# A change to a kernel

A Trainium2 kernel in raw Bass. Each change is traced through the code before it is run; then its result is given, and at the end why.

## The inputs

From the reference program:

~~~python
D_MODEL = 1024
BATCH = 1
SEQ = 256
DEPTH = 2
GRID_W = 64
CTX_LEN = 256
N_MIXERS = 2
HEAD_DIM = 64
N_HEADS = D_MODEL // HEAD_DIM
A_KV_HEADS = 4
A_GROUPS = N_HEADS // A_KV_HEADS
A_WINDOW = 128
A_BLOCK = 128
A_INNER = N_HEADS * HEAD_DIM
A_KV_DIM = A_KV_HEADS * HEAD_DIM
A_IN_DIM = 2 * A_INNER + 2 * A_KV_DIM
B_KH_MAX = 8
B_KW = 16
B_QW = 16
B_REG_W = 2 * B_KW
B_INNER = N_HEADS * HEAD_DIM
B_IN_DIM = 4 * B_INNER
ROPE_BASE = 10000.0
LN_EPS = 1e-5
NEG_INF = -1e30
DEEPNORM_ALPHA = (2.0 * DEPTH) ** 0.25
DEEPNORM_BETA = (8.0 * DEPTH) ** -0.25
N_LAYERS_A = (DEPTH + 1) // 2
N_LAYERS_B = DEPTH // 2
DEPTH_2 = 1
D_MIX = D_MODEL
D_ATTN = D_MIX // 2
N_HEADS_2 = D_ATTN // HEAD_DIM
D_CONV = D_MIX - D_ATTN
D_IN = 3 * D_ATTN + 2 * D_CONV
CONV_WIDTH = 31
DILATED_BRANCHES = ((128, 1), (512, 4), (2048, 16))
ATTN_BLOCK = 128
N_GROUPS = 4
EXPERTS_PER_GROUP = 8
N_EXPERTS = N_GROUPS * EXPERTS_PER_GROUP
TOP_K_INNER = 2
D_EXPERT = D_MODEL // 2
MOE_BLOCK = 256
def setup_inputs(seed=0):
    out = dict(first_inputs(seed))
    for name, value in second_inputs(seed + 1).items():
        if name != "x":
            out[name + "_2"] = value
    return out
def setup_inputs(seed=0):
    import zlib
    import numpy as np
    out = dict(_drawn_inputs(seed))
    spreads = {}
    factors = {'b_ada': 8.0,
     'a_sink': 8.0,
     'b_rel_bias': 4.073,
     'b_mod_2': 5.274,
     'g_norm1_2': 8.0,
     'conv_b_2': 6.868,
     'conv_ln_g_2': 8.0,
     'conv_ln_b_2': 8.0,
     'g_norm2_2': 4.923,
     'b_router_group_2': 8.0,
     'b_router_expert_2': 8.0}
    for name, (base, spread) in spreads.items():
        noise = np.random.default_rng([zlib.crc32(name.encode()), seed]).standard_normal(out[name].shape)
        drawn = base * np.exp(spread * noise) if base else spread * noise
        out[name] = __import__('jax').numpy.asarray(drawn.astype(out[name].dtype))
    for name, factor in factors.items():
        out[name] = (out[name] * factor).astype(out[name].dtype)
    return out
~~~

## The kernel

This version passes the check below. Parts that the changes do not touch are left out, as marked.

~~~python
from contextlib import ExitStack
import numpy as np
import concourse.bass as bass
from concourse import mybir
F32 = mybir.dt.float32
I32 = mybir.dt.int32
ACT = mybir.ActivationFunctionType
ALU = mybir.AluOpType
AX = mybir.AxisListType
P = 128
D = 1024
KT = D // P
S = 256
C = 256
T = S + C
NH = 16
HD = 64
KVH = 4
GRID_W = 64
KW = 16
REL_W, REL_H = 2 * KW - 1, 15
PADW = 2 * GRID_W - 1
BROWS = 6
NH2 = 8
CONV_W = 31
NG, EPG = 4, 8
NE = NG * EPG
# ... lines 28 to 36 left out
    at, n = {}, 0
# ... lines 38 to 40 left out
        at[name] = (n, n + w)
        n += w
    return at, n
def constants():
    at, n = const_layout()
# ... lines 46 to 68 left out
    mult = np.where(d >= 0, (d <= 128) * 1.0 + (d % 4 == 0) + (d % 16 == 0), 0.0)
# ... lines 70 to 72 left out
    first = np.clip(qc - KW // 2, 0, GRID_W - KW)
    put("col", np.where((kc >= first) & (kc < first + KW), 0.0, -BIG)[:, ::-1])
    put("slot", np.tile(np.arange(CAP), (P, 1)))
    put("desc", np.tile(NE - np.arange(NE), (P, 1)))
# ... lines 77 to 88 left out
    for stage, src, l, columns in (
            ("ada0", "w_ada", 0, range(4)), ("a_in", "a_w_in", 0, range(3)),
            ("ada0", "w_ada", 0, (4, 5)),
            ("a_in", "a_w_in", 0, (3, 4)),
            ("ada1", "w_ada", 1, range(4)), ("a_out", "a_w_out", 0, range(2)), ("ada1", "w_ada", 1, (4, 5)),
            ("b_in", "b_w_in", 0, range(8)),
# ... lines 95 to 135 left out
def build(nc, IN, consts_dram, relpad, out):
    CA, CN = const_layout()
    with ExitStack() as ctx:
        def sb(name, shape, dt=F32):
            return ctx.enter_context(nc.sbuf_tensor(name, shape, dt))
        def sem(name):
            return ctx.enter_context(nc.semaphore(name))
# ... lines 143 to 145 left out
        H = sb("H", [P, KT, T])
        U = sb("U", [P, KT * T])
        Q = sb("Q", [P, KT * T])
        G = sb("G", [P, KT * T])
# ... lines 150 to 152 left out
        bias = sb("bias", [P, 4, BROWS * GRID_W])
# ... lines 154 to 157 left out
        mod2 = sb("mod2", [P, 48])
        gain = sb("gain", [P, 2, KT])
# ... lines 160 to 162 left out
        peak = sb("peak", [1, 1], I32)
        peakf = sb("peakf", [P, 1])
        ps = ctx.enter_context(nc.psum_tensor("ps", [P, 8, 512], F32))
        def cs(name):
            return cst[:, CA[name][0]:CA[name][1]]
# ... lines 168 to 173 left out
        ident, meanm, before = cs("ident"), cs("mean"), cs("before")
        eps_ln, eps_rms = cs("eps")[:, 0:1], cs("eps")[:, 1:2]
# ... lines 176 to 189 left out
        sq = Q[:, :].rearrange("p (j t) -> p j t", j=KT)
# ... lines 191 to 197 left out
        qcols = G[:, 6 * T:6 * T + 2 * KT].rearrange("p (m c) -> p m c", c=2)
        mixT = U[:, 0:2048].rearrange("p (j t) -> p j t", j=KT)
# ... lines 200 to 203 left out
        sigb = K[:, 3072:4096].rearrange("p (j t) -> p j t", j=4)
        GLU_W = CONV_W - 1 + S
        glu = G[:, 0:4 * GLU_W].rearrange("p (j t) -> p j t", j=4)
# ... lines 207 to 213 stand in the diff
        wpick = flat[:, 2 * P:4 * P].rearrange("p (t s) -> p t s", t=2)
        wpickT = flat[:, 4 * P:6 * P]
        xg = prob[:, 0, :].rearrange("p (j s) -> p j s", j=KT)
# ... lines 217 to 224 left out
        def modrow(stage, c):
            if c < EARLY.get(stage, 0):
                return rows_beside[stage][:, c]
            return rows_after[:, c % 2, :]
# ... lines 229 to 231 left out
        wr = flat[:, 6 * P:6 * P + KT * 36].rearrange("p (j n) -> p j n", j=KT)
        rbias = flat[:, 9 * P:9 * P + 36]
        keysel = H[:, 0, S:S + 2 * NE].rearrange("p (t e) -> p t e", t=2)
        wsel = H[:, 0, S + 2 * NE:S + 4 * NE].rearrange("p (t e) -> p t e", t=2)
        ones = H[:, 0, S + P:S + 2 * P]
        gfin = H[:, 1:5, S:2 * S]
        foldw = H[:, 5, S:S + P]
# ... lines 239 to 244 stand in the diff
        rel_in, rel_out, rel_zero = sem("rel_in"), sem("rel_out"), sem("rel_zero")
        full = [sem(f"full{i}") for i in range(SLOTS)]
        pe_vec, vec_ok = sem("pe_vec"), sem("vec_ok")
        pe_x, x_ok = sem("pe_x"), sem("x_ok")
        sil_ok = sem("sil_ok")
        st = {n: sem(n + "_done") for n in ("ada0", "a_in", "a_out", "ada1", "b_in", "b_out", "mod_a", "c_in",
                                            "c_out", "mod_b")}
        tk = {(n, e): sem(f"{n}_taken_{e}") for n in ("a_in", "b_in", "c_in") for e in ("act", "dve")}
        tk.update({(n, "dve"): sem(f"{n}_taken_dve") for n in ("a_out", "b_out", "c_out")})
        mod_ok, u_ok = sem("mod_ok"), sem("u_ok")
        raw_ok, hsum_ok, sqsum_ok, sqsum0_ok = sem("raw_ok"), sem("hsum_ok"), sem("sqsum_ok"), sem("sqsum0_ok")
        qcol_ok, qrest_ok = sem("qcol_ok"), sem("qrest_ok")
        rot_done, rope_ok, swap_ok = sem("rot_done"), sem("rope_ok"), sem("swap_ok")
        dve_step, over_step = sem("dve_step"), sem("over_step")
        at = {n: sem(f"at_{n}") for n in ("scores", "max", "exp", "prob", "turned", "copied", "pv", "o")}
        past = {}
# ... lines 261 to 263 left out
        bias_in, bias_ok, bias_used = [sem(f"bias_in{i}") for i in range(4)], sem("bias_ok"), sem("bias_used")
        nm = {}
        for N in ("lna", "lnb", "rms1", "lnc", "rms2"):
            for n in ("mean", "cent", "sq", "var", "std", "out"):
                if N[:2] == "ln" or n not in ("mean", "cent"):
                    nm[N, n] = sem(f"{N}_{n}")
        conv_ok, zero_ok = sem("conv_ok"), sem("zero_ok")
        rt_in, logits, h2r_turn, h2r_ok = sem("rt_in"), sem("logits"), sem("h2r_turn"), sem("h2r_ok")
        gsub, gexp, tdif, texp, sel_ok, ranks = (sem(n) for n in ("gsub", "gexp", "tdif", "texp", "sel_ok", "ranks"))
        peak_ok, pick_ok, wpick_ok = sem("peak_ok"), sem("pick_ok"), sem("wpick_ok")
        wturn, wturn_ok = sem("wturn"), sem("wturn_ok")
        gath, xg_act, xg_dve = sem("gath"), sem("xg_act"), sem("xg_dve")
        gate_done, up_done, down_done = sem("gate_done"), sem("up_done"), sem("down_done")
# ... lines 277 to 284 stand in the diff
        sil_zero = sem("sil_zero")
        extra_in = sem("extra_in")
        scaled = sem("scaled")
        scat, acc_ok = sem("scat"), sem("acc_ok")
        orow_dve, orow_act, out_done = sem("orow_dve"), sem("orow_act"), sem("out_done")
        acc2_ok, ones_ok = sem("acc2_ok"), sem("ones_ok")
        UN = {L: units(L) for L in "abc"}
# ... lines 292 to 303 left out
        def chunk(n, c):
            second, first = isinstance(n, int) and n == 1, isinstance(n, int) and n == 0
# ... lines 306 to 313 left out
        def _(sp):
            def load_bias(heads):
                sp.wait_ge(rel_out, 16)
                sp.wait_ge(at["max"], past["a", "max"] + len(UN["a"]))
                for h in heads:
                    if h >= 4:
                        sp.wait_ge(bias_used, 2 * (h // 2 - 1))
                    for half in range(2):
                        first = (h * REL_H + BROWS - 1 - half) * PADW
                        src = bass.AP(relpad.tensor, first, [[1, GRID_W], [PADW, BROWS], [1, GRID_W]])
# ... lines 324 to 326 left out
            sp.dma_start(cst[:, 0:CF], consts_dram[:, 0:CF]).then_inc(cst_in, 16)
            for n, (stage, src, l, c) in enumerate(PLAN):
# ... lines 329 to 332 left out
                if n >= SLOTS:
                    was = PLAN[n - SLOTS][0]
                    sp.wait_ge(st[was], used[was][PLACE[was].index(n - SLOTS)])
                w = IN[src][l, :, c * COLS:(c + 1) * COLS].rearrange("(k p) n -> p k n", p=P)
                sp.dma_start(slot(n), w).then_inc(full[n % SLOTS], 16)
                if n in (0, 1):
                    rows = IN[("x", "ctx")[n]][0].rearrange("(t p) f -> p t f", p=P)
                    sp.dma_start(xrows[:, 2 * n:2 * n + 2, :], rows).then_inc(x_in[n], 16)
                if n == 4:
                    sp.dma_start(flat[:, 0:CN - CR], consts_dram[:, CR:CN]).then_inc(table_in, 16)
                    sp.dma_start(cst[:, CF:CR], consts_dram[:, CF:CR]).then_inc(table_in, 16)
            wg, wu, wd = (IN[f"w_exp_{n}_2"][0] for n in ("gate", "up", "down"))
            def load_pair(n, e, free):
                for i, w in enumerate((wg, wu, wd)):
                    for x in range(2):
                        view, landed, _ = chunk(n, 2 * i + x)
                        free(2 * i + x)
                        sp.dma_start(view.rearrange("p k n -> p (k n)"),
                                     w[bass.ds(e + x, 1)].rearrange("e (p k) n -> p (e k n)", p=P)
                                     ).then_inc(landed, 16)
            def after_plan(c):
                stage = PLAN[len(PLAN) - SLOTS + c][0]
# ... lines 355 to 361 stand in the diff
                load_pair(n, pair * 2, lambda c: sp.wait_ge((gate_done, up_done, down_done)[c // 2], n))
            load_pair(2, 4, lambda c: sp.wait_ge(*((up_done, 1), (down_done, 1), (down_done, 1),
                                                   (up_done, 2), (down_done, 2), (down_done, 2))[c]))
            with sp.Fori(3, LATE) as pair:
                stream(pair, pair)
            for x in range(2):
                view, here, _ = chunk(LATE, x)
                sp.wait_ge(gate_done, LATE)
                sp.dma_start(view.rearrange("p k n -> p (k n)"), wg[2 * LATE + x].rearrange("(p k) n -> p (k n)", p=P)
                             ).then_inc(here, 16)
            for i, w, free, rest in ((1, wu, up_done, late_up), (2, wd, down_done, late_down)):
                sp.wait_ge(free, LATE)
                for half in range(2):
                    for x in range(2):
                        view, here, _ = chunk(LATE, 2 * i + x)
                        k = view.shape[1] // 2
                        src = w[2 * LATE + x].rearrange("(p k) n -> p k n", p=P)
                        sp.dma_start(view[:, half * k:(half + 1) * k, :].rearrange("p k n -> p (k n)"),
                                     src[:, half * k:(half + 1) * k, :].rearrange("p k n -> p (k n)")
                                     ).then_inc((here, rest)[half], 16)
            sp.wait_ge(peak_ok, 1)
# ... lines 383 to 412 left out
                    pool.tensor_tensor(tile, tile, cs("col").unsqueeze(1).broadcast_to([P, BROWS, GRID_W]),
                                       ALU.add).then_inc(bias_ok, 1)
# ... lines 415 to 425 left out
            pool.tensor_scalar(foldw, ones, cs("fold")[:, 2:3], None, ALU.mult).then_inc(ones_ok, 1)
        @block.tensor
        def _(pe):
            mm, tr = nc.tensor.matmul, nc.tensor.transpose
# ... lines 430 to 442 left out
            def turn_rows(half):
                pe.wait_ge(x_in[half], 16)
# ... lines 445 to 460 left out
            def fold(stage, c, v0, nv, bank):
                pe.wait_ge(row_ok, CHUNKS[stage] + c + 1)
                row = modrow(stage, c)
                for m in range(4):
                    col = (S if stage != "ada0" and c < 4 else 0) + (4 * c + m) * nv
# ... lines 466 to 471 stand in the diff
                    stream(stage, c, banks[c % 2])
                    if c != chunks[0]:
                        fold(stage, c - 1, v0, nv, to)
                fold(stage, chunks[-1], v0, nv, to)
# ... lines 476 to 528 left out
            def rotate(i):
                if 1 <= i <= 10:
# ... lines 531 to 536 left out
                    src = qT[:, r, 0:S] if r < 8 else kTa[:, r - 8, 0:S]
# ... lines 538 to 541 left out
            def attention(L, q_of, k_of, v_of, stage, v0, nv):
# ... lines 543 to 557 left out
                for n, (p, kind, qb, kts) in enumerate(un):
# ... lines 559 to 569 left out
                    if n >= 2:
                        pe.wait_ge(at["o"], past[L, "o"] + n - 1)
                    for i, kt in enumerate(kts):
                        if i % 2 == 0:
                            pe.wait_ge(at["copied"], past[L, "copied"] + halves(un, n) + i // 2 + 1)
# ... lines 575 to 578 left out
                    last.then_inc(at["pv"], 1)
            def half(h):
# ... lines 581 to 584 left out
            def k_a(h, kts):
                kv = h // (NH // KVH)
                src = kTa if kv % 2 == h % 2 else kSa
                return src[half(h), kv // 2, kts[0] * P:(kts[-1] + 1) * P]
            def v_a(h, kt):
                kv = h // (NH // KVH)
                return va[:, kt, kv * HD:(kv + 1) * HD]
            pe.wait_ge(rope_ok, 10)
            pe.wait_ge(swap_ok, 2)
# ... lines 594 to 600 stand in the diff
                        landed(n)
                    if m >= 4 and ks[0] == 0:
                        pe.wait_ge(tk[stage, "dve"], m - 3)
                    for k in ks:
                        last = mm(ps[:, m % 4, 0:width], slot(n)[:, k, (m % 4) * P:(m % 4 + 1) * P], src[:, k, 0:width],
                                  start=(k == 0), stop=(k == KT - 1))
                    if k == KT - 1:
                        last.then_inc(st[stage], 1)
                if late < KT:
                    for m in range(4):
                        part(m, range(late))
                    pe.wait_ge(nm["lnc", "out"], 4)
                    for m in range(4):
# ... lines 614 to 619 stand in the diff
                    last = mm(ps[:, bank, 0:width], mat, src[:, j, 0:width], start=(j == 0), stop=(j == n - 1))
                last.then_inc(done, 1)
            def norm_stats(N, src, width, before, gates):
                feature_sum(4, meanm, H, KT, width, before, nm[N, "mean"])
                stage, v0, nv = gates
# ... lines 625 to 629 left out
            pe.wait_ge(at["o"], past["a", "o"] + len(UN["a"]) - 1)
            modulation("ada1", range(2, 4), 0, 2, (4, 5), 6)
            pe.wait_ge(at["o"], past["a", "o"] + len(UN["a"]))
            out_proj("a_out", oT, T)
            pe.wait_ge(mod_ok, 3)
            def raw_q(m, ks):
# ... lines 636 to 638 left out
                if m < 4:
                    pe.wait_ge(tk["a_out", "dve"], 5 + m)
                else:
                    pe.wait_ge(tk["b_in", "dve"], m - 3)
# ... lines 643 to 672 left out
            pe.wait_ge(tk["b_in", "act"], sum(j[4] == "act" for j in JOBS["b_in"]))
            pe.wait_ge(mod_ok, 4)
# ... lines 675 to 677 left out
            pe.wait_ge(at["o"], past["b", "o"] + len(UN["b"]) - 1)
            modulation("mod_a", range(2, 4), 2, 1, (4, 5), 6)
            pe.wait_ge(at["o"], past["b", "o"] + len(UN["b"]))
            out_proj("b_out", oT, S)
            pe.wait_ge(mod_ok, 5)
# ... lines 683 to 685 left out
            pe.wait_ge(tk["c_in", "act"], sum(j[4] == "act" for j in JOBS["c_in"]))
            pe.wait_ge(tk["c_in", "dve"], 4)
            pe.wait_ge(mod_ok, 6)
# ... lines 689 to 691 left out
            pe.wait_ge(at["o"], past["c", "o"] + len(UN["c"]) - 1)
            stream("mod_b", 3, 5)
            pe.wait_ge(conv_ok, 4)
            feature_sum(4, meanm, convo, 4, S, conv_ok, nm["lnc", "mean"])
            stream("mod_b", 4, 3)
            pe.wait_ge(mod_ok, 7)
            fold("mod_b", 3, 2, 1, 6)
            feature_sum(2, meanm, csq, 4, S, nm["lnc", "sq"], nm["lnc", "var"])
# ... lines 700 to 741 stand in the diff
                    for t in range(2):
                        last = mm(ps[:, j // 4, (j % 4) * P:(j % 4 + 1) * P], h2rows[:, t, j * P:(j + 1) * P],
                                  pick[:, t, :], start=(t == 0), stop=(t == 1))
                    if j % 4 == 3:
                        last.then_inc(gath, 1)
            def scatter(n, blocks=range(4)):
                pe.wait_ge(wturn_ok, n + 1)
                for i in blocks:
# ... lines 750 to 752 left out
                    mm(ps[:, ACC_BANK[i], :], wpickT[:, t * P:(t + 1) * P], yrows[:, c * 512:(c + 1) * 512],
                       start=True, stop=True).then_inc(scat, 1)
            def experts(r, pair, first=False, final=False):
                n = r * PAIRS + pair
# ... lines 757 to 763 stand in the diff
                for i, done in enumerate((gate_done, up_done)):
                    for x in range(2):
                        pe.wait_ge(*chunk(n, 2 * i + x)[1:])
                    for k in range(KT):
                        if late and i == 1 and k == KT // 2:
# ... lines 769 to 785 left out
                elif not first:
                    pe.wait_ge(xg_act, n + 2)
                    scatter(n - 1)
                for x in range(2):
                    pe.wait_ge(*chunk(n, 4 + x)[1:])
                pe.wait_ge(hidT_ok, n + 1)
                pe.wait_ge(wpick_ok, n + 1)
                for t in range(2):
                    last = tr(ps[:, 4, t * P:(t + 1) * P], wpick[:, t, :], ident)
                last.then_inc(wturn, 1)
                for k in range(4):
                    if late and k == 2:
                        pe.wait_ge(late_down, 32)
                    for c in range(2):
                        for x in range(2):
                            last = mm(ps[x * CAP:(x + 1) * CAP, 5 + c, :], hidT[:, k, x * CAP:(x + 1) * CAP],
                                      chunk(n, 4 + x)[0][:, k, c * 512:(c + 1) * 512], start=(k == 0), stop=(k == 3))
                        if k == 3:
                            last.then_inc((down_half, down_done)[c], 1)
                if final:
                    pe.wait_ge(acc_ok, n * 4)
                    scatter(n)
            def all_pairs(r):
                gather(r * PAIRS)
                experts(r, 0, first=True)
                if r == 0:
                    experts(r, 1)
                with pe.Fori(1 if r else 2, PAIRS - 1) as pair:
# ... lines 814 to 819 stand in the diff
            with ExitStack() as passes:
                for r in range(1, PASSES):
                    passes.enter_context(pe.If(most > CAP * r))
# ... lines 823 to 825 left out
        def _(act):
            a = nc.scalar.activation
            row = 0
            for name, n in VEC:
                src = IN[name]
# ... lines 831 to 835 left out
            act.dma_start(crows, IN["conv_w_2"][0]).then_inc(taps_in, 16)
            act.dma_start(sink[:, :], IN["a_sink"].broadcast_to([P, NH])).then_inc(sink_in, 16)
# ... lines 838 to 841 left out
            def mod_rows(stage, chunks, banks):
                for c in chunks:
# ... lines 844 to 846 left out
                    row = modrow(stage, c)
                    src = ps[:, banks[c % len(banks)], :]
                    if len(row.shape) == 3:
                        src = src.rearrange("p (i t) -> p i t", i=2)
# ... lines 851 to 867 left out
            def attention(L, stage):
                un = UN[L]
                def exps(n):
# ... lines 871 to 875 left out
                    for x in range(2):
                        last = a(prob[:, n % AHEAD, x * T:x * T + w], ps[:, 2 * (n % 2) + x, 0:w], ACT.Exp,
                                 bias=s[:, 1, x:x + 1], accum_out=None if L == "c" else s[:, 2, x:x + 1])
# ... lines 879 to 901 left out
            def root(N, bank, width, eps, scale=1.0):
                act.wait_ge(nm[N, "var"], 1)
                a(rstd[:, 0:width], ps[:, bank, 0:width], ACT.Sqrt, bias=eps, scale=scale).then_inc(nm[N, "std"], 1)
# ... lines 905 to 943 left out
            g_fin = IN["g_final_2"]
            act.dma_start(gfin, bass.AP(g_fin.tensor, g_fin.offset, [[0, P], [S, 4], [1, S]])).then_inc(rt_in, 16)
            act.dma_start(wr[:, :, 0:NG], IN["w_router_group_2"][0].rearrange("(k p) n -> p k n", p=P)
# ... lines 947 to 952 stand in the diff
            norm_stats("lnb", "mod_a", S)
            squares("rms1", H, sq2, KT, S, nm["lnb", "out"])
            root("rms1", 4, S, eps_rms)
            def rms_out(N, base, dst, gain_of, shift_of):
                for j in range(KT):
                    act.wait_ge(scaled, base + j + 1)
                    if shift_of:
                        ins = a(dst[:, j, 0:S], dst[:, j, 0:S], ACT.Identity, scale=gain_of(j), bias=shift_of(j))
                    else:
                        ins = a(dst[:, j, 0:S], dst[:, j, 0:S], ACT.Copy, scale=gain_of(j))
                    ins.then_inc(nm[N, "out"], 1)
# ... lines 964 to 974 left out
            act.wait_ge(at["o"], past["c", "o"] + len(UN["c"]))
            act.dma_start(brow, IN["b_mod_2"][0:1, 5 * D:6 * D]).then_inc(rt_in, 16)
            mod_rows("mod_b", (3,), (3, 5))
            squares("lnc", convo, csq, 4, S, nm["lnc", "cent"])
            mod_rows("mod_b", (4,), (3, 5))
            root("lnc", 2, S, eps_rms, scale=float(D // HID))
            mod_rows("mod_b", (5,), (3, 5))
            for j in range(4):
# ... lines 983 to 1012 stand in the diff
                a(sgl, ps[:, 2, :], ACT.Silu).then_inc(sg_ok, 1)
                if not final:
                    take_gather(n + 1)
                act.wait_ge(hid_turn, n + 1)
                a(hidT[:, :, :], ps[:, 4, :], ACT.Copy).then_inc(hidT_ok, 1)
                act.wait_ge(wturn, n + 1)
                a(wpickT, ps[:, 4, 0:2 * P], ACT.Copy).then_inc(wturn_ok, 1)
# ... lines 1020 to 1025 left out
            act.wait_ge(peak_ok, 1)
# ... lines 1027 to 1033 left out
            for i in range(4):
                c, t = i // 2, i % 2
                act.wait_ge(acc_ok, 4 * PAIRS - 3 + i)
                half = slice(c * 512, (c + 1) * 512)
# ... lines 1038 to 1046 left out
        def _(dve):
            v = nc.vector
            steps = [0]
            def step(ins):
                steps[0] += 1
                ins.then_inc(dve_step, 1)
            def settle():
                dve.wait_ge(dve_step, steps[0])
# ... lines 1055 to 1063 left out
            for i in range(2 * KT):
                half, j = i // KT, i % KT
# ... lines 1066 to 1084 left out
            def take_columns(l, c0, c1):
                bank, off = ((7, 4)[c0 > 0], 0) if l == 0 else ((6, 7)[c0 > 0], S if c0 == 0 else 0)
# ... lines 1087 to 1121 left out
            def attention(L, prepare):
# ... lines 1123 to 1157 left out
                def take_out(n):
                    p, kind, qb, _ = un[n]
                    dve.wait_ge(at["pv"], past[L, "pv"] + n + 1)
                    src = ps[:, 6 + n % 2, 0:P]
# ... lines 1162 to 1210 left out
            def residual(stage, l, parts, after=None):
                dve.wait_ge(mod_ok, 2 * l + 2)
                for m in range(KT):
# ... lines 1214 to 1216 left out
                    for i, (c0, c1) in enumerate(parts):
                        ins = v.scalar_tensor_tensor(H[:, m, c0:c1], ps[:, m % 4, c0:c1], mod[:, l, 16 + m, i:i + 1],
# ... lines 1219 to 1230 left out
            def invert(N, w):
                dve.wait_ge(nm[N, "std"], 1)
                step(v.reciprocal(rstd[:, 0:w], rstd[:, 0:w]))
                settle()
            def scale_all(dst, src, w):
                for j in range(KT):
                    v.tensor_tensor(dst[:, j, 0:w], src[:, j, 0:w], rstd[:, 0:w], ALU.mult).then_inc(scaled, 1)
# ... lines 1238 to 1294 left out
            for i, (kind, m, _, _, eng) in enumerate(jobs):
                if eng == "dve" and kind != "q":
                    dve.wait_ge(st["b_in"], i + 1)
                    dst = kTb[:, m, :] if kind == "k" else vb[:, m[1], m[0] * 512:(m[0] + 1) * 512]
# ... lines 1299 to 1337 left out
            for k in range(1, CONV_W):
                for j in range(4):
                    dve.wait_ge(dve_step, base + 4 * (k - 1) + j + 1)
                    ins = v.scalar_tensor_tensor(convo[:, j, :], glu[:, j, k:k + S], conv_taps[:, j, k:k + 1],
# ... lines 1342 to 1344 left out
                    else:
                        ins.then_inc(conv_ok, 1)
            attention("c", bias_c)
            take_mod2(CHUNKS["mod_b"] + 3, S, 24, 36, 6)
            dve.wait_ge(nm["lnc", "mean"], 1)
# ... lines 1350 to 1352 left out
            for j in range(4):
                v.tensor_tensor(convo[:, j, :], convo[:, j, :], probT[:, 0:S], ALU.subtract
                                ).then_inc(nm["lnc", "cent"], 1)
            dve.wait_ge(nm["lnc", "std"], 1)
            step(v.reciprocal(rstd[:, 0:S], rstd[:, 0:S]))
            settle()
            for j in range(4):
                v.tensor_tensor(convo[:, j, :], convo[:, j, :], rstd[:, 0:S], ALU.mult).then_inc(acc2_ok, 1)
# ... lines 1361 to 1373 stand in the diff
                return route[:, i, 0:8].rearrange("p (t g) -> p t g", t=2)
            def r2(i, a=0):
                return route[:, i, a:a + 2]
            def bc(x, n):
                return x.unsqueeze(2).broadcast_to([P, 2, n])
            def do(ins):
# ... lines 1380 to 1403 stand in the diff
            do(v.tensor_reduce(r2(10), rr(3), AX.X, ALU.max))
            first_max(rr(13), rr(9), rr(3), r2(10), NE, cs("desc"))
# ... lines 1406 to 1428 stand in the diff
                                cs("slot").unsqueeze(1).unsqueeze(1).broadcast_to([P, 2, 2, CAP]), ALU.is_equal
                                ).then_inc(pick_ok, 1)
            def weigh(n, pair):
                dve.wait_ge(pick_ok, n + 1)
                v.tensor_tensor(wpick.rearrange("p t (e s) -> p t e s", e=2),
                                pick.rearrange("p t (e s) -> p t e s", e=2),
                                wsel[:, :, bass.ds(pair * 2, 2)].unsqueeze(3).broadcast_to([P, 2, 2, CAP]), ALU.mult
# ... lines 1436 to 1442 stand in the diff
                    y = yacc[:, i % 2, (i // 2) * 512:(i // 2 + 1) * 512]
                    v.tensor_tensor(y, ps[:, b, :], y, ALU.add).then_inc(acc_ok, 1)
            def experts(r, pair, first=False, final=False):
# ... lines 1446 to 1451 stand in the diff
                    choose(n + 1, pair + 1)
                dve.wait_ge(up_done, n + 1)
                dve.wait_ge(sg_ok, n + 1)
# ... lines 1455 to 1460 left out
                for c, done in enumerate((down_half, down_done)):
                    dve.wait_ge(done, n + 1)
                    v.tensor_tensor(yrows[:, c * 512:(c + 1) * 512], ps[:, 5 + c, :],
                                    gate_row[:, c * 512:(c + 1) * 512], ALU.mult).then_inc(yr_ok, 1)
                if final:
# ... lines 1466 to 1478 stand in the diff
            with ExitStack() as passes:
                for r in range(1, PASSES):
                    passes.enter_context(dve.If(most > CAP * r))
                    do_over(v.tensor_scalar(keysel[:, :, :], keysel[:, :, :], -1.0 * CAP, None, ALU.add))
# ... lines 1483 to 1486 left out
            v.tensor_tensor(fin[:, 4:6], fin[:, 0:2], fin[:, 2:4], ALU.add).then_inc(sum_ok, 1)
# ... lines 1488 to 1491 left out
            v.reciprocal(fin[:, 6:8], fin[:, 4:6]).then_inc(inv_ok, 1)
# ... lines 1493 to 1500 left out
def kernel(**inputs):
# ... lines 1502 to 1513 left out
    relpad = nc.dram_tensor("relpad", (NH * REL_H, PADW), _mybir.dt.float32, kind="Internal").ap()
# ... lines 1515 to 1518 left out
~~~

## The check

Each version is built for the chip and then run in the instruction-level simulator with its race detector on. The run must end, and the outputs must be finite and agree with the reference within bounds. A version can fail by a data race, a semaphore race, a deadlock, NaN or inf, wrong values, a read of memory that it has not written, or a refusal by the build. The simulator fills memory that was never written with NaN and refuses most reads of bytes that still belong to an earlier tile.

## Change 1, to the kernel above

~~~diff
--- before.py
+++ after.py
@@ -207,7 +207,7 @@
         convo = G[:, 2048:3072].rearrange("p (j t) -> p j t", j=4)
         csq = G[:, 3072:4096].rearrange("p (j t) -> p j t", j=4)
         sq2 = Q[:, 0:2048].rearrange("p (j t) -> p j t", j=KT)
-        h2T = Q[:, 2048:4096].rearrange("p (j t) -> p j t", j=KT)
+        ssum = Q[:, 2048:2048 + S]
         yacc = U[:, 0:2048].rearrange("p (t f) -> p t f", t=2)
         h2rows = U[:, 2048:4096].rearrange("p (t f) -> p t f", t=2)
         pick = flat[:, 0:2 * P].rearrange("p (t s) -> p t s", t=2)
@@ -239,6 +239,13 @@
         gate_row = cst[:, CA["dist"][0]:CA["dist"][0] + D]
         brow = gate_row[0:1, :]
         LATE = PAIRS - 1
+        perm = H[:, 6, S:S + 5 * KT].rearrange("p (r j) -> p r j", r=5)
+        shift_p, gain_p = perm[:, 3, :], perm[:, 4, :]
+        NL = NG + NE
+        wsum, rb = H[:, 7, S:S + NL], H[:, 7, S + NL:S + 2 * NL]
+        lgt = H[:, 7, S + 2 * NL:S + 4 * NL].rearrange("p (t e) -> p t e", t=2)
+        rcol = H[:, 7, S + 4 * NL:S + 4 * NL + 4].rearrange("p (r t) -> p r t", r=2)
+        TURN = (6, 7, 4, 3)
         table_in = sem("table_in")
         cst_in, vec_in, sink_in = sem("cst_in"), sem("vec_in"), sem("sink_in")
         x_in, taps_in, taps_ok = [sem("x_in"), sem("ctx_in")], sem("taps_in"), sem("taps_ok")
@@ -277,8 +284,9 @@
         sg_ok, hid_ok, hid_turn, hidT_ok = sem("sg_ok"), sem("hid_ok"), sem("hid_turn"), sem("hidT_ok")
         down_half, yr_ok = sem("down_half"), sem("yr_ok")
         late_up, late_down = sem("late_up"), sem("late_down")
-        spread_ok, gate_ok = sem("spread_ok"), sem("gate_ok")
-        h_turn, h_row = sem("h_turn"), sem("h_row")
+        spread_ok, gate_ok, h_row = sem("spread_ok"), sem("gate_ok"), sem("h_row")
+        wr_ok, wsum_done, rb_ok, ssum_ok, rcol_ok, total = (sem(n) for n in (
+            "wr_ok", "wsum_done", "rb_ok", "ssum_ok", "rcol_ok", "total"))
         sq_ok, sum_ok, root_ok, inv_ok, z_ok = (sem(n) for n in ("sq_ok", "sum_ok", "root_ok", "inv_ok", "z_ok"))
         row_ok, col_done = sem("row_ok"), sem("col_done")
         CHUNKS = {"ada0": 0, "ada1": 6, "mod_a": 12, "mod_b": 18}
@@ -355,7 +363,7 @@
                 sp.wait_ge(st[stage], used[stage][PLACE[stage].index(len(PLAN) - SLOTS + c)])
             load_pair(0, 0, after_plan)
             def after_first(c):
-                sp.wait_ge(*((at["o"], past["c", "o"] + len(UN["c"])), (nm["lnc", "out"], 4), (h2r_ok, 4),
+                sp.wait_ge(*((at["o"], past["c", "o"] + len(UN["c"])), (nm["lnc", "out"], 4), (nm["rms2", "var"], 1),
                              (gate_done, 1), (gate_done, 1), (up_done, 1))[c])
             load_pair(1, 2, after_first)
             def stream(n, pair):
@@ -466,6 +474,13 @@
                     part = row[:, m // 2, (m % 2) * P:(m % 2 + 1) * P] if len(row.shape) == 3 else row[:, m * P:(m + 1) * P]
                     last = mm(ps[:, bank, col:col + nv], part,
                               cs("fold")[:, v0:v0 + nv], start=True, stop=True)
+                if stage == "mod_b":
+                    half = (c % 2) * HD
+                    strided = row.rearrange("p (n j) -> p j n", j=KT)
+                    for j in range(KT):
+                        col = S + 32 + KT * (c // 2) + j
+                        last = mm(ps[half:half + HD, bank, col:col + 1], strided[:, j, :], cs("fold")[:, v0:v0 + 1],
+                                  start=True, stop=True)
                 last.then_inc(col_done, 1)
             def modulation(stage, chunks, v0, nv, banks, to):
                 for c in chunks:
@@ -594,7 +609,7 @@
             pe.wait_ge(tk["a_in", "dve"], 4)
             pe.wait_ge(tk["a_in", "act"], 18)
             attention("a", q_a, k_a, v_a, "ada1", 0, 2)
-            def out_proj(stage, src, width, late=KT):
+            def out_proj(stage, src, width, late=KT, after=None):
                 def part(m, ks):
                     n = PLACE[stage][m // 4]
                     if m % 4 == 0:
@@ -614,6 +629,8 @@
                         part(m, range(late, KT))
                 for m in range(4 if late < KT else 0, KT):
                     part(m, range(KT))
+                    if after:
+                        after(m)
             def feature_sum(bank, mat, src, n, width, ready, done):
                 for j in range(n):
                     pe.wait_ge(ready, j + 1)
@@ -700,42 +717,61 @@
             stream("mod_b", 5, 5)
             pe.wait_ge(at["o"], past["c", "o"] + len(UN["c"]))
             pe.wait_ge(nm["lnc", "std"], 1)
-            out_proj("c_out", mixT, S, late=4)
-            feature_sum(4, meanm, sq2, KT, S, nm["rms2", "sq"], nm["rms2", "var"])
-            pe.wait_ge(rt_in, 96)
+            def token_logits(k):
+                pe.wait_ge(tk["c_out", "dve"], k + 1)
+                for t in range(2):
+                    last = mm(ps[:, 5, t * 64:t * 64 + NL], H[:, k, t * P:(t + 1) * P], wr[:, k, :],
+                              start=(k == 0), stop=(k == KT - 1))
+                if k == KT - 1:
+                    last.then_inc(logits, 1)
+            def turn_h(b):
+                t, f0 = b % 2, (b // 2) * 4
+                pe.wait_ge(tk["c_out", "dve"], f0 + 4)
+                for f in range(4):
+                    last = tr(ps[:, TURN[b], f * P:(f + 1) * P], H[:, f0 + f, t * P:(t + 1) * P], ident)
+                last.then_inc(h2r_turn, 1)
+            def beside_c(m):
+                if m == 4:
+                    pe.wait_ge(wr_ok, 1)
+                    pe.wait_ge(ones_ok, 2)
+                    mm(ps[:, 4, 0:NL], ones, wsum, start=True, stop=True).then_inc(wsum_done, 1)
+                    token_logits(0)
+                    token_logits(1)
+                if m == 5:
+                    token_logits(2)
+                    token_logits(3)
+                    turn_h(0)
+                    turn_h(1)
+                if m >= 6:
+                    token_logits(m - 2)
+            out_proj("c_out", mixT, S, late=4, after=beside_c)
+            token_logits(KT - 2)
+            pe.wait_ge(ssum_ok, KT - 2)
             for t in range(2):
-                for k in range(KT):
-                    if t == 0:
-                        pe.wait_ge(nm["rms2", "out"], k + 1)
-                    last = mm(ps[:, 0, t * 64:t * 64 + 36], h2T[:, k, t * P:(t + 1) * P], wr[:, k, :],
-                              start=(k == 0), stop=(k == KT - 1))
-            last.then_inc(logits, 1)
-            for b in range(4):
-                t, f0 = b // 2, (b % 2) * 4
-                for f in range(4):
-                    last = tr(ps[:, 1 + b, f * P:(f + 1) * P], h2T[:, f0 + f, t * P:(t + 1) * P], ident)
-                last.then_inc(h2r_turn, 1)
-            pe.wait_ge(ones_ok, 2)
-            pe.wait_ge(mod_ok, 8)
+                mm(ps[:, 5, 384 + t:385 + t], ssum[:, t * P:(t + 1) * P], ones[:, 0:1], start=True, stop=False)
+            token_logits(KT - 1)
+            pe.wait_ge(nm["rms2", "sq"], KT)
+            for t in range(2):
+                last = mm(ps[:, 5, 384 + t:385 + t], sq2[:, KT - 1, t * P:(t + 1) * P], ones[:, 0:1],
+                          start=False, stop=True)
+            last.then_inc(nm["rms2", "var"], 1)
+            pe.wait_ge(rb_ok, 1)
+            turn_h(2)
+            turn_h(3)
             for i, c in enumerate((4, 5)):
                 pe.wait_ge(row_ok, CHUNKS["mod_b"] + c + 1)
-                mm(ps[:, 7 - i, :], foldw, modrow("mod_b", c), start=True, stop=False)
-                mm(ps[:, 7 - i, :], ones[0:1, :], brow[:, i * 512:(i + 1) * 512], start=False, stop=True
+                mm(ps[:, 1 + i, :], foldw, modrow("mod_b", c), start=True, stop=False)
+                mm(ps[:, 1 + i, :], ones[0:1, :], brow[:, i * 512:(i + 1) * 512], start=False, stop=True
                    ).then_inc(spread_ok, 1)
-            for b in range(4):
-                t, f0 = b // 2, (b % 2) * 4
-                pe.wait_ge(h2r_ok, b + 1)
-                for f in range(4):
-                    last = tr(ps[:, 1 + b, f * P:(f + 1) * P], H[:, f0 + f, t * P:(t + 1) * P], ident)
-                last.then_inc(h_turn, 1)
             sel = route[:, 14, :].rearrange("p (t e) -> p t e", t=2)
             pe.wait_ge(sel_ok, 1)
             pe.wait_ge(ones_ok, 1)
             mm(ps[:, 5, 0:NE], before, sel[:, 0, :], start=True, stop=True)
-            mm(ps[:, 5, NE:2 * NE], ones, sel[:, 0, :], start=True, stop=False)
-            mm(ps[:, 5, NE:2 * NE], before, sel[:, 1, :], start=False, stop=True)
-            mm(ps[:, 5, 64:64 + NE], ones, sel[:, 0, :], start=True, stop=False)
-            mm(ps[:, 5, 64:64 + NE], ones, sel[:, 1, :], start=False, stop=True).then_inc(ranks, 1)
+            mm(ps[:, 5, NE:2 * NE], before, sel[:, 1, :], start=True, stop=False)
+            mm(ps[:, 5, NE:2 * NE], ones, sel[:, 0, :], start=False, stop=True).then_inc(ranks, 1)
+            def totals():
+                mm(ps[:, 5, 64:64 + NE], ones, sel[:, 0, :], start=True, stop=False)
+                mm(ps[:, 5, 64:64 + NE], ones, sel[:, 1, :], start=False, stop=True).then_inc(total, 1)
             def gather(n):
                 pe.wait_ge(pick_ok, n + 1)
                 for j in range(KT):
@@ -757,7 +793,10 @@
                 pe.wait_ge(xg_act, n + 1)
                 pe.wait_ge(xg_dve, n + 1)
                 if first and r == 0:
+                    totals()
                     pe.wait_ge(h_row, 4)
+                    pe.wait_ge(gate_ok, 2)
+                    pe.wait_ge(peak_ok, 1)
                 if not first:
                     pe.wait_ge(acc_ok, (n - 1) * 4)
                 late = final and r == 0
@@ -814,6 +853,7 @@
                     experts(r, pair)
                 experts(r, PAIRS - 1, final=True)
             pe.wait_ge(h2r_ok, 4)
+            pe.wait_ge(gate_ok, 1)
             all_pairs(0)
             pe.wait_ge(peak_ok, 1)
             most = pe.value_load(peak[:, :], min_val=0, max_val=S)
@@ -947,6 +987,8 @@
                           ).then_inc(rt_in, 16)
             act.dma_start(wr[:, :, NG:NG + NE], IN["w_router_expert_2"][0].rearrange("(k p) n -> p k n", p=P)
                           ).then_inc(rt_in, 16)
+            for i, src in enumerate((IN["b_mod_2"][0, 3 * D:4 * D], IN["b_mod_2"][0, 4 * D:5 * D], IN["g_norm2_2"][0])):
+                act.dma_start(perm[:, i, :], src.rearrange("(p j) -> p j", p=P)).then_inc(rt_in, 16)
             act.dma_start(rbias[:, 0:NG], IN["b_router_group_2"].broadcast_to([P, NG])).then_inc(rt_in, 16)
             act.dma_start(rbias[:, NG:NG + NE], IN["b_router_expert_2"].broadcast_to([P, NE])).then_inc(rt_in, 16)
             mod_rows("mod_a", range(2, 4), (4, 5))
@@ -983,30 +1025,33 @@
                 act.wait_ge(acc2_ok, j + 1)
                 a(mixT[:, 4 + j, :], convo[:, j, :], ACT.Silu, scale=vc("conv_ln_g_2", j),
                   bias=vc("conv_ln_b_2", j)).then_inc(nm["lnc", "out"], 1)
+            a(qcols[:, 0, 0:1], eps_rms, ACT.Sqrt)
             squares("rms2", H, sq2, KT, S, tk["c_out", "dve"])
-            root("rms2", 4, S, eps_rms)
-            rms_out("rms2", 2 * KT, h2T, lambda j: gain[:, 1, j:j + 1], lambda j: mod2[:, 24 + j:25 + j])
-            def take_rows(b):
+            act.wait_ge(nm["rms2", "var"], 1)
+            a(rcol[:, 0, :], ps[:, 5, 384:386], ACT.Sqrt, bias=eps_rms, scale=1.0 / D).then_inc(nm["rms2", "std"], 1)
+            act.wait_ge(rcol_ok, 1)
+            for b in range(4):
+                t, half = b % 2, b // 2
                 act.wait_ge(h2r_turn, b + 1)
-                dst = h2rows[:, b // 2, :].rearrange("q (j p) -> q j p", j=KT)[:, :, (b % 2) * 64:(b % 2 + 1) * 64]
-                a(dst, ps[:, 1 + b, :].rearrange("q (p j) -> q j p", j=KT), ACT.Copy).then_inc(h2r_ok, 1)
-            take_rows(0)
-            take_rows(1)
+                dst = h2rows[:, t, :].rearrange("q (j p) -> q j p", j=KT)[:, :, half * 64:(half + 1) * 64]
+                a(dst, ps[:, TURN[b], :].rearrange("q (p j) -> q j p", j=KT), ACT.Copy, scale=rcol[:, 1, t:t + 1]
+                  ).then_inc(h2r_ok, 1)
             act.wait_ge(gsub, 1)
             a(route[:, 2, 0:8], route[:, 1, 0:8], ACT.Exp).then_inc(gexp, 1)
-            take_rows(2)
-            take_rows(3)
+            for i in range(2):
+                act.wait_ge(spread_ok, i + 1)
+                a(gate_row[:, i * 512:(i + 1) * 512], ps[:, 1 + i, :], ACT.Copy).then_inc(gate_ok, 1)
             for b in range(4):
-                act.wait_ge(h_turn, b + 1)
-                a(yacc[:, b // 2, (b % 2) * 512:(b % 2 + 1) * 512], ps[:, 1 + b, :], ACT.Copy).then_inc(h_row, 1)
+                t, half = b % 2, b // 2
+                a(yacc[:, t, half * 512:(half + 1) * 512], ps[:, TURN[b], :], ACT.Copy).then_inc(h_row, 1)
             act.wait_ge(tdif, 1)
             a(route[:, 11, 2:4], route[:, 11, 0:2], ACT.Exp).then_inc(texp, 1)
-            for i in range(2):
-                act.wait_ge(spread_ok, i + 1)
-                a(gate_row[:, i * 512:(i + 1) * 512], ps[:, 7 - i, :], ACT.Copy).then_inc(gate_ok, 1)
             def take_gather(n):
                 act.wait_ge(gath, n * 2 + 1)
-                a(xg[:, 0:4, :], ps[:, 0, :], ACT.Copy).then_inc(xg_act, 1)
+                for j in range(4):
+                    last = a(xg[:, j, :], ps[:, 0, j * P:(j + 1) * P], ACT.Identity, scale=gain_p[:, j:j + 1],
+                             bias=shift_p[:, j:j + 1])
+                last.then_inc(xg_act, 1)
             def experts(r, pair, final=False):
                 n = r * PAIRS + pair
                 act.wait_ge(gate_done, n + 1)
@@ -1361,13 +1406,34 @@
             take_mod2(CHUNKS["mod_b"] + 4, S + 12, 36, 40, 6)
             dve.wait_ge(mod_ok, 8)
             gains(1, "g_norm2_2", 32)
+            v.tensor_tensor(shift_p, ps[:, 6, S + 32:S + 40], perm[:, 0, :], ALU.add)
+            step(v.tensor_tensor(gain_p, ps[:, 6, S + 40:S + 48], perm[:, 1, :], ALU.add))
+            settle()
+            step(v.scalar_tensor_tensor(gain_p, gain_p, 1.0, perm[:, 2, :], ALU.add, ALU.mult))
+            dve.wait_ge(rt_in, 144)
+            for k in range(KT):
+                w, sh = wr[:, k, :], mod2[:, 24 + k:25 + k]
+                step(v.tensor_scalar(wsum, w, sh, None, ALU.mult) if k == 0 else
+                     v.scalar_tensor_tensor(wsum, w, sh, wsum, ALU.mult, ALU.add))
+                settle()
+            for k in range(KT):
+                ins = v.tensor_scalar(wr[:, k, :], wr[:, k, :], gain[:, 1, k:k + 1], None, ALU.mult)
+            ins.then_inc(wr_ok, 1)
             for m in range(KT):
                 dve.wait_ge(st["c_out"], m + 1)
                 v.scalar_tensor_tensor(H[:, m, 0:S], ps[:, m % 4, 0:S], mod2[:, 16 + m:17 + m], H[:, m, 0:S],
                                        ALU.mult, ALU.add).then_inc(tk["c_out", "dve"], 1)
-            dve.wait_ge(tk["c_out", "dve"], KT)
-            invert("rms2", S)
-            scale_all(h2T, H, S)
+                if m >= 2:
+                    dve.wait_ge(nm["rms2", "sq"], m)
+                    if m >= 3:
+                        dve.wait_ge(ssum_ok, m - 2)
+                    v.tensor_tensor(ssum, sq2[:, 0, :] if m == 2 else ssum, sq2[:, m - 1, :], ALU.add
+                                    ).then_inc(ssum_ok, 1)
+                if m == 5:
+                    dve.wait_ge(wsum_done, 1)
+                    v.tensor_tensor(rb, ps[:, 4, 0:NL], rbias, ALU.add).then_inc(rb_ok, 1)
+            dve.wait_ge(nm["rms2", "std"], 1)
+            v.reciprocal(rcol[:, 1, :], rcol[:, 0, :]).then_inc(rcol_ok, 1)
             def rr(i):
                 return route[:, i, :].rearrange("p (t e) -> p t e", t=2)
             def r8(i):
@@ -1380,24 +1446,25 @@
                 step(ins)
                 settle()
             dve.wait_ge(logits, 1)
-            dve.wait_ge(rt_in, 96)
-            lg = ps[:, 0, 0:128].rearrange("p (t e) -> p t e", t=2)
-            do(v.tensor_tensor(r8(0), lg[:, :, 0:NG], rbias[:, 0:NG].unsqueeze(1).broadcast_to([P, 2, NG]), ALU.add))
-            do(v.tensor_tensor(rr(3), lg[:, :, NG:NG + NE], rbias[:, NG:NG + NE].unsqueeze(1).broadcast_to([P, 2, NE]),
-                               ALU.add))
-            do(v.tensor_reduce(r2(4), r8(0), AX.X, ALU.max))
-            v.tensor_tensor(r8(1), r8(0), bc(r2(4), NG), ALU.subtract).then_inc(gsub, 1)
+            dve.wait_ge(rcol_ok, 1)
+            for t in range(2):
+                step(v.scalar_tensor_tensor(lgt[:, t, :], ps[:, 5, t * 64:t * 64 + NL], rcol[:, 1, t:t + 1], rb,
+                                            ALU.mult, ALU.add))
+            settle()
+            gl = lgt[:, :, 0:NG]
+            do(v.tensor_reduce(r2(4), gl, AX.X, ALU.max))
+            v.tensor_tensor(r8(1), gl, bc(r2(4), NG), ALU.subtract).then_inc(gsub, 1)
             def first_max(onehot, score, x, top, n, desc):
                 do(v.tensor_tensor(score, x, bc(top, n), ALU.is_equal))
                 do(v.tensor_tensor(score, score, desc.unsqueeze(1).broadcast_to([P, 2, n]), ALU.mult))
                 do(v.tensor_reduce(r2(5), score, AX.X, ALU.max))
                 do(v.tensor_tensor(onehot, score, bc(r2(5), n), ALU.is_equal))
-            first_max(r8(6), r8(7), r8(0), r2(4), NG, cs("desc")[:, NE - NG:NE])
+            first_max(r8(6), r8(7), gl, r2(4), NG, cs("desc")[:, NE - NG:NE])
             do(v.tensor_scalar(r8(6), r8(6), BIG, -BIG, ALU.mult, ALU.add))
             for t in range(2):
                 e3 = route[:, 3, t * NE:(t + 1) * NE].rearrange("p (g e) -> p g e", g=NG)
                 pen = route[:, 6, t * NG:(t + 1) * NG].unsqueeze(2).broadcast_to([P, NG, EPG])
-                do(v.tensor_tensor(e3, e3, pen, ALU.add))
+                do(v.tensor_tensor(e3, lgt[:, t, NG:NL].rearrange("p (g e) -> p g e", g=NG), pen, ALU.add))
             do(v.tensor_reduce(r2(8), rr(3), AX.X, ALU.max))
             first_max(rr(12), rr(9), rr(3), r2(8), NE, cs("desc"))
             do(v.scalar_tensor_tensor(rr(3), rr(12), -3 * BIG, rr(3), ALU.mult, ALU.add))
@@ -1406,23 +1473,25 @@
             sel = rr(14)
             v.tensor_tensor(sel, rr(12), rr(13), ALU.add).then_inc(sel_ok, 1)
             v.tensor_tensor(r2(11), r2(10), r2(8), ALU.subtract).then_inc(tdif, 1)
-            dve.wait_ge(gexp, 1)
-            do(v.tensor_reduce(r2(15), r8(2), AX.X, ALU.add))
-            dve.wait_ge(texp, 1)
-            do(v.tensor_scalar(r2(15, 2), r2(11, 2), 1.0, None, ALU.add))
-            do(v.tensor_tensor(r2(15, 4), r2(15, 0), r2(15, 2), ALU.mult))
-            do(v.reciprocal(r2(15, 6), r2(15, 4)))
-            do(v.tensor_tensor(r2(15, 8), r2(15, 6), r2(11, 2), ALU.mult))
-            do(v.tensor_tensor(rr(12), rr(12), bc(r2(15, 6), NE), ALU.mult))
-            do(v.tensor_tensor(rr(13), rr(13), bc(r2(15, 8), NE), ALU.mult))
-            do(v.tensor_tensor(wsel[:, :, :], rr(12), rr(13), ALU.add))
             dve.wait_ge(ranks, 1)
             dve.wait_ge(sel_ok, 1)
             rk = ps[:, 5, 0:2 * NE].rearrange("p (t e) -> p t e", t=2)
             do(v.scalar_tensor_tensor(keysel[:, :, :], rk, 1.0, sel, ALU.add, ALU.mult))
             do(v.tensor_scalar(keysel[:, :, :], keysel[:, :, :], -1.0, None, ALU.add))
-            do(v.tensor_reduce(peakf[:, :], ps[:, 5, 64:64 + NE], AX.X, ALU.max))
-            v.tensor_copy(peak[:, :], peakf[0:1, :]).then_inc(peak_ok, 1)
+            def weights():
+                dve.wait_ge(gexp, 1)
+                do(v.tensor_reduce(r2(15), r8(2), AX.X, ALU.add))
+                dve.wait_ge(texp, 1)
+                do(v.tensor_scalar(r2(15, 2), r2(11, 2), 1.0, None, ALU.add))
+                do(v.tensor_tensor(r2(15, 4), r2(15, 0), r2(15, 2), ALU.mult))
+                do(v.reciprocal(r2(15, 6), r2(15, 4)))
+                do(v.tensor_tensor(r2(15, 8), r2(15, 6), r2(11, 2), ALU.mult))
+                do(v.tensor_tensor(rr(12), rr(12), bc(r2(15, 6), NE), ALU.mult))
+                do(v.tensor_tensor(rr(13), rr(13), bc(r2(15, 8), NE), ALU.mult))
+                do(v.tensor_tensor(wsel[:, :, :], rr(12), rr(13), ALU.add))
+                dve.wait_ge(total, 1)
+                do(v.tensor_reduce(peakf[:, :], ps[:, 5, 64:64 + NE], AX.X, ALU.max))
+                v.tensor_copy(peak[:, :], peakf[0:1, :]).then_inc(peak_ok, 1)
             def choose(n, pair):
                 v.tensor_tensor(pick.rearrange("p t (e s) -> p t e s", e=2),
                                 keysel[:, :, bass.ds(pair * 2, 2)].unsqueeze(3).broadcast_to([P, 2, 2, CAP]),
@@ -1436,7 +1505,10 @@
                                 ).then_inc(wpick_ok, 1)
             def take_gather(n):
                 dve.wait_ge(gath, n * 2 + 2)
-                v.tensor_copy(xg[:, 4:8, :], ps[:, 1, :]).then_inc(xg_dve, 1)
+                for j in range(4, KT):
+                    ins = v.tensor_scalar(xg[:, j, :], ps[:, 1, (j - 4) * P:(j - 3) * P], gain_p[:, j:j + 1],
+                                          shift_p[:, j:j + 1], ALU.mult, ALU.add)
+                ins.then_inc(xg_dve, 1)
             def accumulate(n):
                 for i, b in enumerate(ACC_BANK):
                     dve.wait_ge(scat, n * 4 + i + 1)
@@ -1446,6 +1518,9 @@
                 n = r * PAIRS + pair
                 if not (first and r == 0):
                     dve.wait_ge(wturn, n)
+                else:
+                    dve.wait_ge(h_row, 4)
+                    dve.wait_ge(gate_ok, 2)
                 weigh(n, pair)
                 if not final:
                     dve.wait_ge(wpick_ok, n + 1)
@@ -1466,13 +1541,13 @@
                     accumulate(n)
             def all_pairs(r):
                 choose(r * PAIRS, 0)
+                if r == 0:
+                    weights()
                 take_gather(r * PAIRS)
                 experts(r, 0, first=True)
                 with dve.Fori(1, PAIRS - 1) as pair:
                     experts(r, pair)
                 experts(r, PAIRS - 1, final=True)
-            dve.wait_ge(h_row, 4)
-            dve.wait_ge(gate_ok, 2)
             all_pairs(0)
             dve.wait_ge(peak_ok, 1)
             most = dve.value_load(peak[:, :], min_val=0, max_val=S)
~~~

### Trace

1. Hunks, in order.
- `h2T` goes. `ssum` takes Q[2048:2304].
- New views in H's context half: `perm`/`shift_p`/`gain_p` (tile 6), `wsum`, `rb`, `lgt`, `rcol` (tile 7). TURN banks are 6, 7, 4, 3.
- Semaphores: `h_turn` goes; `wr_ok`, `wsum_done`, `rb_ok`, `ssum_ok`, `rcol_ok`, `total` come.
- SP: chunk 2 of pair 1 waits on rms2 var instead of `h2r_ok`.
- PE: `fold` adds strided columns at bank S+32..S+47. `out_proj` gets `after`. Logits, sum of squares and row turns use raw H in banks 5, 6, 7, 4, 3. Spread moves to banks 1, 2. `totals` is split off. Expert 0 gets more waits.
- ACT: three `perm` DMAs on `rt_in`, a dummy Sqrt into `qcols`, scaled row copies, affine gather.
- DVE: permuted shift and gain, `wsum`, `wr` scaling, `ssum`, `rb`, `rcol`, routing from `lgt`, `weights()` after `choose`, affine gather.

2. Sizes. `perm` has 5*8 = 40 columns. Tile 7 uses 36+36+72+4 = 148 columns of 256. `gfin` covers tiles 1 to 4, `foldw` tile 5, and `keysel`, `wsel` and `ones` tile 0. No overlap among these views.

3. Permuted layout. `strided` gives feature n*8+j of a 512-column chunk. For c=0 the output is partitions 0..63, and for c=1 64..127, column S+32+j. c=2 and 3 go to S+40+j. The DMA `"(p j) -> p j"` puts feature f at partition f//8, column f%8. The row copy places block b at half = b//2, and the gather's tile j has partition f//8. The three agree. `row.rearrange("p (n j) -> p j n")` needs a two-axis row. Whether mod_b's early rows have two axes is in left-out lines.

4. Algebra. The logit becomes r * sum(H * gain * wr) + sum(shift * wr) + bias. `wsum` is built with `settle()` on each trip before `wr` is scaled in place, so it sees unscaled weights. Empty slots in `xg` now hold the shift instead of zero. Their `wpick` column is 0, so the scatter adds 0 times a finite number. Correct in form.

5. `rt_in` count. The DMAs are gfin 1, wr 2, perm 3, rbias 2, brow 1: nine, so 144. That matches `dve.wait_ge(rt_in, 144)`. The question is what stands before that wait. The DVE order is:
`v.tensor_tensor(shift_p, ps[:, 6, S + 32:S + 40], perm[:, 0, :], ALU.add)`,
`step(v.tensor_tensor(gain_p, ps[:, 6, S + 40:S + 48], perm[:, 1, :], ALU.add))`,
then a read of `perm[:, 2, :]`, and only then `dve.wait_ge(rt_in, 144)`. All three reads are of DMA-written bytes. The preceding `dve.wait_ge(mod_ok, 8)` concerns the modulation columns, not the DMA. A DMA's bytes are guaranteed by its full completion count (the Trainium skill, "DMA: Bandwidth & Descriptors"), and an ACT compute instruction issued after the DMA proves nothing. The old code waited on `rt_in` only near the logits, and no printed line gives DVE an earlier one. `perm` is thus written by DMA and read by DVE unordered.

6. Dummy activation: `a(qcols[:, 0, 0:1], eps_rms, ACT.Sqrt)` writes G column 6T = 3072, inside `csq`. PE's reads of `csq` ended before `nm["lnc", "var"]`, which ACT has waited for. SP's second chunk of pair 1 waits for `nm["lnc", "out"]` 4, incremented just before this write. A gate chunk is 4096 columns, G's size, so a second race is possible there. `chunk`'s body is left out, so this stays open.

7. DVE residual loop. At m=2, `sq` >= 2, `ssum` = sq0+sq1. At m=3 it waits `ssum_ok` 1 and adds sq2. At m=7 it waits `ssum_ok` 5 and adds sq6. The total is six increments, matching PE's KT-2. At m=5 it waits for `wsum_done`, which PE issues after part 4 without needing DVE's m=5. PE's `turn_h(0)` at m=5 needs tk 4, available by then. No cycle.

8. Written bits in bank 5. `token_logits(0)` issues t=0 at columns 0..35 with start, then t=1 at 64..99 with start. Both outputs span 128 partitions. A start clears the bits of the whole bank on those quadrants (the Trainium skill, "PSUM — Partial Sum Buffer"). The t=1 start clears t=0's bits, so k=1, t=0 overwrites and loses k=0. Later the two `ssum` matmuls at columns 384 and 385 use `start=True` before `token_logits(KT - 1)`. They clear the logits' bits, so k=7 overwrites both token tiles and the logits hold one feature tile in eight. The start at 385 also clears column 384's bit, so the closing sq7 matmul overwrites t=0's `ssum` part. Routing and the norm of half the tokens would be wrong. The old loop had t outermost, one group at a time. This is a second fault.

9. Bank reuse. Bank 6 is turned after tk 4, behind DVE's reads of S+32..S+47. Bank 4's `wsum` result is read before `rb_ok`, and `turn_h(3)`'s bank 3 waits tk 8. Banks 1 and 2 were read by residual m=5 and 6, covered by the same wait. The gather needs `gate_ok` 1 for bank 1, present as `pe.wait_ge(gate_ok, 1)`. These close.

10. SP's changed wait: rms2 var comes after PE's reads of `ssum` and `sq2[7]`, and DVE's reads of `sq2` precede `ssum_ok` 6. Q is free by then.

11. `rcol`: DVE reciprocal after std, then `rcol_ok` is waited on by ACT and by DVE itself before `lgt`. Closed. `yacc` copies precede `h_row` 4, now waited on in experts before `accumulate`. `totals` runs before `total` is waited on inside `weights()`, while `choose` has already released the gather, so there is no cycle: PE needs `xg_dve`, which DVE gives only after `weights()`.

12. That last line is checked again. PE `experts(0, first)` waits `xg_act` and `xg_dve` before `totals()`. DVE's `all_pairs` runs `choose`, `weights()` (which waits `total`), then `take_gather`, which increments `xg_dve`. If `wait_ge(xg_dve, 1)` stands before `totals()`, then PE waits for `xg_dve`, DVE waits for `total`, and neither moves. The printed order is `pe.wait_ge(xg_act, n + 1)`, `pe.wait_ge(xg_dve, n + 1)`, `if first and r == 0: totals()`. Step 11's "no cycle" is wrong. `total` has no other source: PE's `gather(0)` does not call `totals`. The `total` wait sits inside `weights()`, before `take_gather(r * PAIRS)`. This is a deadlock on every schedule, provided PE gets that far.

13. Weighing. Three faults stand on printed lines: the unordered read of `perm` (step 5), lost partial sums (step 8), and the wait cycle between `xg_dve` and `total` (step 12). The cycle is certain, provided PE gets that far. The `perm` read comes earlier in the program and is unordered on every schedule, so a race detector meets it before the engines stall. The forecast is a data race on `perm`, with the deadlock as the close second.

Verdict before the run: it fails with a data race (chance of passing: 2 in 100).

### Result

The version failed with a data race.

~~~text
RaceCondition: Single-core race (core 0)
READ(H) without proper synchronization with prior op WRITE(H) that updates rt_in to 64, but this READ only waited on rt_in >= 0. The prior op is SDMA packets on HWDGE queue of Activation (qActDynamicHW) engines 0,1,2,3,4,5,6,7,8,9,10,11,12,13,14,15 (#18 on engine 0).
Prior Instruction I-4988 : ACT DMACopy out=[dt.float32@H_set+3328:[[4096, 128], [1, 8]]] in=[dt.float32@in_b_mod_2_set+3072:[[8, 128], [1, 8]]] queue=qActDynamicHW mode=Copy oob_is_err=True cce_op=AluOpType.bypass single_packet=False ant_dge_precooked=True  update:S[rt_in]+=16
Current Instruction I-6869 : DVE TensorTensor wait:S[dve_step]>=355 out=[dt.float32@H_set+3352:[[4096, 128], [1, 8]]] in=[dt.float32@ps_set+3360:[[4096, 128], [1, 8]], dt.float32@H_set+3328:[[4096, 128], [1, 8]]] op=AluOpType.add 
~~~

## Trying a fix

Step 5 found this fault: I-6869 is the `shift_p` add reading `perm[:, 0, :]`. I-4988, its load, raises `rt_in` to 64, while DVE's count is 0. The nine-load wait for 144 must precede all three `perm` reads. Steps 8 and 12, and likely 6, need mending too.

~~~diff
--- before.py
+++ after.py
@@ -722,5 +722,5 @@
                 for t in range(2):
                     last = mm(ps[:, 5, t * 64:t * 64 + NL], H[:, k, t * P:(t + 1) * P], wr[:, k, :],
-                              start=(k == 0), stop=(k == KT - 1))
+                              start=(k == 0 and t == 0), stop=(k == KT - 1))
                 if k == KT - 1:
                     last.then_inc(logits, 1)
@@ -749,5 +749,5 @@
             pe.wait_ge(ssum_ok, KT - 2)
             for t in range(2):
-                mm(ps[:, 5, 384 + t:385 + t], ssum[:, t * P:(t + 1) * P], ones[:, 0:1], start=True, stop=False)
+                mm(ps[:, 5, 384 + t:385 + t], ssum[:, t * P:(t + 1) * P], ones[:, 0:1], start=False, stop=False)
             token_logits(KT - 1)
             pe.wait_ge(nm["rms2", "sq"], KT)
@@ -794,5 +794,4 @@
                 pe.wait_ge(xg_dve, n + 1)
                 if first and r == 0:
-                    totals()
                     pe.wait_ge(h_row, 4)
                     pe.wait_ge(gate_ok, 2)
@@ -847,4 +846,6 @@
             def all_pairs(r):
                 gather(r * PAIRS)
+                if r == 0:
+                    totals()
                 experts(r, 0, first=True)
                 if r == 0:
@@ -1026,5 +1027,5 @@
                 a(mixT[:, 4 + j, :], convo[:, j, :], ACT.Silu, scale=vc("conv_ln_g_2", j),
                   bias=vc("conv_ln_b_2", j)).then_inc(nm["lnc", "out"], 1)
-            a(qcols[:, 0, 0:1], eps_rms, ACT.Sqrt)
+            a(rcol[:, 0, 0:1], eps_rms, ACT.Sqrt)
             squares("rms2", H, sq2, KT, S, tk["c_out", "dve"])
             act.wait_ge(nm["rms2", "var"], 1)
@@ -1407,9 +1408,9 @@
             dve.wait_ge(mod_ok, 8)
             gains(1, "g_norm2_2", 32)
+            dve.wait_ge(rt_in, 144)
             v.tensor_tensor(shift_p, ps[:, 6, S + 32:S + 40], perm[:, 0, :], ALU.add)
             step(v.tensor_tensor(gain_p, ps[:, 6, S + 40:S + 48], perm[:, 1, :], ALU.add))
             settle()
             step(v.scalar_tensor_tensor(gain_p, gain_p, 1.0, perm[:, 2, :], ALU.add, ALU.mult))
-            dve.wait_ge(rt_in, 144)
             for k in range(KT):
                 w, sh = wr[:, k, :], mod2[:, 24 + k:25 + k]
~~~

The early wait covers all nine loads; none needs DVE's later work. One start in bank 5 clears its bits, so the logits and both sums accumulate. `totals()` after the gather breaks the `xg_dve` and `total` cycle; `pick_ok` orders it behind DVE's rank reads. The dummy Sqrt goes to `rcol`, which ACT rewrites, away from SP's load. Left-out lines, `ACC_BANK` and earlier buffer release could still hide a fault, but the printed counts close. Chance of passing: 77 in 100.

The patched version stopped with an error in the simulator.

~~~text
RuntimeError: I-2986: start=False matmul into ps outside an open accumulation group in that PSUM bank (none started, already stopped, or the data belongs to another group): missing start=True?
~~~

### A second try, on top of the first

The first try's cause holds, but its patch in bank 5 fell short. The PE first reaches `token_logits(0)` after `wr_ok`, which follows the `perm` reads, so that race is gone. The message names I-2986, a `start=False` matmul outside an open group. The first such matmul in program order is k=7, t=1: in that bank the patch has already stopped at k=7, t=0. Restoring the starts inside the interleaving would clear the other group's bits, as step 8 says. A repair can open and close one group at a time: t=0 beside the projection, then t=1, then each token sum. The raw tiles of `H` remain for t=1.

~~~diff
--- before.py
+++ after.py
@@ -718,10 +718,9 @@
             pe.wait_ge(at["o"], past["c", "o"] + len(UN["c"]))
             pe.wait_ge(nm["lnc", "std"], 1)
-            def token_logits(k):
+            def token_logits(k, t=0):
                 pe.wait_ge(tk["c_out", "dve"], k + 1)
-                for t in range(2):
-                    last = mm(ps[:, 5, t * 64:t * 64 + NL], H[:, k, t * P:(t + 1) * P], wr[:, k, :],
-                              start=(k == 0 and t == 0), stop=(k == KT - 1))
-                if k == KT - 1:
+                last = mm(ps[:, 5, t * 64:t * 64 + NL], H[:, k, t * P:(t + 1) * P], wr[:, k, :],
+                          start=(k == 0), stop=(k == KT - 1))
+                if t == 1 and k == KT - 1:
                     last.then_inc(logits, 1)
             def turn_h(b):
@@ -747,10 +746,11 @@
             out_proj("c_out", mixT, S, late=4, after=beside_c)
             token_logits(KT - 2)
+            token_logits(KT - 1)
+            for k in range(KT):
+                token_logits(k, 1)
             pe.wait_ge(ssum_ok, KT - 2)
-            for t in range(2):
-                mm(ps[:, 5, 384 + t:385 + t], ssum[:, t * P:(t + 1) * P], ones[:, 0:1], start=False, stop=False)
-            token_logits(KT - 1)
             pe.wait_ge(nm["rms2", "sq"], KT)
             for t in range(2):
+                mm(ps[:, 5, 384 + t:385 + t], ssum[:, t * P:(t + 1) * P], ones[:, 0:1], start=True, stop=False)
                 last = mm(ps[:, 5, 384 + t:385 + t], sq2[:, KT - 1, t * P:(t + 1) * P], ones[:, 0:1],
                           start=False, stop=True)
~~~

Every group of the logits and sums in bank 5 now runs from its start to its stop before the next start, and a start clears bits, not finished data. `logits` still rises once, after both token tiles, and `var` once, after both sums. No wait is added that DVE or ACT could close into a cycle. What remains is the moved `totals()`, the bank turns, the SP loads over G and Q, and left-out lines. Chance of passing: 80 in 100.

The patched version passed the check.

The run confirms the two patches together; the patched version was not run on a chip. The early `rt_in` wait cures the race. Splitting bank 5 gives up the overlap of token tile 1's logits with the projection. The passing run excludes the cycle of step 12, but no run tested the `totals()` move or the dummy Sqrt move alone, and the latter rests on likely, left-out lines. The first try's "so the logits and both sums accumulate" did not hold in the simulator, which refused that patch.

## Why change 1 failed

The rule that decides the race is that a DMA's data has landed only once its full increment has arrived (the Trainium skill, "DMA: Bandwidth & Descriptors"). `mod_ok` does not cover these loads. Before the change neither `perm` nor its reads existed, so nothing had to protect them. On a chip nothing protects the reads either, and they may take stale bytes if a load is late; whether one would be late was not run.

The second rule concerns bank 5. A start clears the written bits of the whole bank in the quadrants it writes (the Trainium skill, "PSUM — Partial Sum Buffer"), so accumulating groups with a start each may not be interleaved there. By the same page a chip would allow one start followed by disjoint columns without one. The simulator refused the first try, in which the `start=False` matmul k=7, t=1 comes after the bank was already stopped at k=7, t=0. Groups run one after another satisfy both, since a start leaves finished data alone.

The third rule is that two engines may not each wait for what the other gives only after its own wait, as with `xg_dve` and `total`.

The trace in hindsight. The forecast was right, and step 5 decided it.

Step 11 is false at "so there is no cycle": PE waits for `xg_dve` before `totals()`, and DVE waits for `total` before the `take_gather` that gives `xg_dve`. Step 12 corrects it.

The faults of steps 8 and 12 follow from the printed code, but no run reached either in its original form. The first try's run showed only the simulator's refusal of its own patch in bank 5. The patched version has neither fault.

Step 6's doubt about `qcols` against an SP load rested on the left-out `chunk`. The patched version writes elsewhere, so its passing does not tell whether the old place raced. Step 3's row shape and step 10's placing of the chunk in Q also rested on left-out lines. The build and the runs accepted them without showing those lines.

To carry over. When a change adds DMA loads to a shared semaphore and new reads of their bytes, recount the full total and check that the reading engine's wait for it stands before the first read, not just before a later one. Where accumulating matmul groups share a PSUM bank and its quadrants, check that no group's start falls between the first and last matmul of another; the simulator here also refused a `start=False` matmul after the bank was already stopped.
